# A change to a kernel

A Trainium2 kernel in raw Bass. Each change is traced through the code before it is run; then its result is given, and at the end why.

## The inputs

From the reference program:

~~~python
D_MODEL = 1024
BATCH = 1
SEQ = 2048
DEPTH = 1
HEAD_DIM = 64
A_HEADS = 8
B_HEADS = 8
B_KV_HEADS = 2
IDX_HEADS = 4
IDX_DIM = 64
TOPK_MAX = 256
WINDOW = 128
BLOCK = 128
N_BUCKETS = 32
MAX_DISTANCE = 128
D_FF = 3072
CONV_W = 3
LN_EPS = 1e-5
ALPHA = (2 * DEPTH) ** 0.25
BETA = (8 * DEPTH) ** -0.25
A_Q = A_HEADS * HEAD_DIM
A_KV = HEAD_DIM
IDX_Q = IDX_HEADS * IDX_DIM
IDX_K = IDX_DIM
IDX_W = IDX_HEADS
B_Q = B_HEADS * HEAD_DIM
B_KV = B_KV_HEADS * HEAD_DIM
GATE = 2 * D_MODEL
IN_SIZES = (A_Q, A_KV, A_KV, IDX_Q, IDX_K, IDX_W, B_Q, B_KV, B_KV, GATE)
IN_VALUE_SLOTS = (2, 8)
D_IN = sum(IN_SIZES)
SPLIT_POINTS = tuple(int(c) for c in np.cumsum(IN_SIZES)[:-1])
kernel_name = "hybrid_dsa_swa_sink_gated_deepnorm"
_drawn_inputs = setup_inputs
def setup_inputs(seed: int = 0) -> dict:
    key = jax.random.key(seed)
    ks = jax.random.split(key, 16)
    f32 = jnp.float32
    nrm = lambda k, shape, s: jax.random.normal(k, shape, f32) * s
    col_scale = jnp.concatenate([
        jnp.full((n,), BETA if idx in IN_VALUE_SLOTS else 1.0, f32)
        for idx, n in enumerate(IN_SIZES)])
    return {
        "x": nrm(ks[0], (BATCH, SEQ, D_MODEL), 1.0),
        "w_in": nrm(ks[1], (DEPTH, D_MODEL, D_IN), D_MODEL ** -0.5) * col_scale,
        "w_pa": nrm(ks[2], (DEPTH, A_Q, D_MODEL), A_Q ** -0.5 * BETA),
        "w_pb": nrm(ks[3], (DEPTH, B_Q, D_MODEL), B_Q ** -0.5 * BETA),
        "w_o": nrm(ks[4], (DEPTH, D_MODEL, D_MODEL), D_MODEL ** -0.5 * BETA),
        "attn_sinks": nrm(ks[5], (DEPTH, B_HEADS), 0.5),
        "rel_bias": nrm(ks[6], (N_BUCKETS, A_HEADS + B_HEADS), 0.5),
        "ln1_g": 1.0 + nrm(ks[7], (DEPTH, D_MODEL), 0.02),
        "ln1_b": nrm(ks[8], (DEPTH, D_MODEL), 0.02),
        "w_up": nrm(ks[9], (DEPTH, D_MODEL, 2 * D_FF), D_MODEL ** -0.5 * BETA),
        "conv_w": nrm(ks[10], (DEPTH, CONV_W, 2 * D_FF), CONV_W ** -0.5),
        "conv_b": nrm(ks[11], (DEPTH, 2 * D_FF), 0.02),
        "w_down": nrm(ks[12], (DEPTH, D_FF, D_MODEL), D_FF ** -0.5 * BETA),
        "ln2_g": 1.0 + nrm(ks[13], (DEPTH, D_MODEL), 0.02),
        "ln2_b": nrm(ks[14], (DEPTH, D_MODEL), 0.02),
    }
def setup_inputs(seed=0):
    import zlib
    import numpy as np
    out = dict(_drawn_inputs(seed))
    spreads = {}
    factors = {'w_pa': 4.281,
     'w_pb': 3.557,
     'w_o': 2.741,
     'attn_sinks': 29.528,
     'rel_bias': 7.048,
     'ln1_g': 7.754,
     'ln1_b': 8.184,
     'conv_b': 8.0,
     'ln2_g': 7.512,
     'ln2_b': 7.876}
    for name, (base, spread) in spreads.items():
        noise = np.random.default_rng([zlib.crc32(name.encode()), seed]).standard_normal(out[name].shape)
        drawn = base * np.exp(spread * noise) if base else spread * noise
        out[name] = __import__('jax').numpy.asarray(drawn.astype(out[name].dtype))
    for name, factor in factors.items():
        out[name] = (out[name] * factor).astype(out[name].dtype)
    return out
~~~

## The kernel

This version passes the check below. Parts that the changes do not touch are left out, as marked.

~~~python
from contextlib import ExitStack
import concourse.bass as bass
from concourse import mybir
ALU = mybir.AluOpType
ACT = mybir.ActivationFunctionType
AX = mybir.AxisListType
F32 = mybir.dt.float32
F32R = mybir.dt.float32r
BF16 = mybir.dt.bfloat16
I32 = mybir.dt.int32
P = 128
SEQ, DM, DH = 2048, 1024, 64
NB = SEQ // P
KT = DM // P
HEADS = 8
QW = HEADS * P
# ... lines 17 to 27 left out
CH = 512
NCH = SEQ // CH
BAND = 384
class Stage:
# ... lines 32 to 41 left out
    def sb(self, name, shape, dt):
        return self.ctx.enter_context(self.nc.sbuf_tensor(f"{self.name}_{name}", shape, dt))
    def ps(self, name, shape, dt=F32):
        return self.ctx.enter_context(self.nc.psum_tensor(f"{self.name}_{name}", shape, dt))
    def sem(self, name):
        self.sems.append(self.nc.alloc_semaphore(f"{self.name}_{name}"))
        return self.sems[-1]
    def block(self):
        return self.ctx.enter_context(self.nc.Block())
def f32(ap):
    return ap.bitcast(F32)
def split3(pe, out, ahi, alo, bhi, blo, first, last):
    pe.matmul(out, ahi, bhi, start=first, stop=False)
    pe.matmul(out, ahi, blo, start=False, stop=False)
    return pe.matmul(out, alo, bhi, start=False, stop=last)
def stage_front(nc, xt, w_idx, w_main, rel, onehot, zt, mask, bands, ident):
# ... lines 58 to 64 stand in the diff
        HALF = 10
        tiles = [C_QB + P * i for i in range(22)] + [P * i for i in range(5)]
        NT, RW, RO = len(tiles), 3, 4
        xh = s.sb("xh", [P, 2, KT, CH], F32R)
        early = ExitStack()
        def first(name, shape, dt):
            return early.enter_context(nc.sbuf_tensor(f"frt_{name}", shape, dt))
        xr = first("xr", [P, 2, KT, CH], F32)
        early.close()
        xl = s.sb("xl", [P, 2, KT, CH], F32R)
        wh = s.sb("wh", [P, RW, KT, P], F32R)
        wr = first("wr", [P, RW, KT, P], F32)
        early.close()
        wl = s.sb("wl", [P, RW, KT, P], F32R)
        out = s.sb("out", [P, RO, CH], F32)
        wi = s.sb("wi", [P, NB, IDX_HEADS], F32)
# ... lines 81 to 87 stand in the diff
        il = first("il", [P, KT, WI], F32R)
        ih = first("ih", [P, KT, WI], F32R)
        oh = first("oh", [P, 2, BAND], F32)
        row = first("row", [16, 2, BAND], F32)
        val = first("val", [P, 16], F32)
        wt = first("wt", [IDX_HEADS, CH], F32)
        early.close()
# ... lines 95 to 101 stand in the diff
        rank = s.sb("rank", [P, SEQ], F32)
        junk = s.sb("junk", [P, 2, SEQ], BF16)
# ... lines 104 to 117 stand in the diff
        items = [(l, a) for l in range(last) for a in range(2)]
        for turn in range(2):
            items += [(l, a + 2 * turn) for a in range(2) for l in range(last, NT)]
        items += [(NT + l, a + 2) for l in range(last) for a in range(2)]
        NL, NM = NT + last, len(items)
        x_load = [2 + a for l, a in items]
        final = [max(j for j in range(NM) if items[j][0] == l) for l in range(NL)]
        x_free = {2: None, 3: None, 4: max(j for j in range(NM) if x_load[j] == 2), 5: max(j for j in range(NM) if x_load[j] == 3)}
        plan = [("x", 0, 0), ("iw", 0, 0), ("x", 0, 1), ("iw", 1, 0), ("x", 1, 0), ("x", 1, 1)]
        fill, todo = [], [(j, k) for j in range(NM) for k in range(KT)]
        def columns(c):
            return [("col", c, 8 * t + k) for t in range(3) for k in range(KT)]
        def moves(c):
            return [("move", c, t) for t in range(3)]
        plan += columns(0) + moves(0) + [("tab", 0, 0), ("x", 2, 0), ("x", 2, 1)] + columns(1) + moves(1)
        plan += [("w", 0, 0), ("wt", 0, 0), ("x", 3, 0), ("x", 3, 1)]
        fill = columns(2)
        plan += fill[:2] + [("score", 0, 0)] + fill[2:4] + [("score", 1, 0)] + fill[4:6] + [("wt", 1, 0), ("w", 1, 0)] + fill[6:] + moves(2)
        fill = columns(3)
        for g in range(upto[0], upto[1]):
            plan += [("score", g, 0)] + fill[:3]
            fill = fill[3:]
# ... lines 140 to 146 stand in the diff
            at.append((clock, ("score", g, 0)))
            if g == upto[1] + 1:
                at.append((clock, ("wt", 3, 0)))
            for j, k in todo[:2]:
                clock += 0.69
                at.append((clock, ("main", j, k)))
            todo = todo[2:]
            dclock = max(dclock, clock) + 3.1 * work[g][2] / CH + 0.2
        ends = [0.0] * NM
        for t, (op, j, k) in at:
            if op == "main":
                ends[j] = t
        for j, k in todo:
# ... lines 160 to 183 stand in the diff
        @block.sync
        def _(sp):
            def load_x(i, h):
                a = i % 2
                if i == 2 or i == 3:
                    sp.wait_ge(S["cm"], 3 * (i - 1))
                elif i >= 4:
                    sp.wait_ge(S["mm"], x_free[i] + 1)
                sp.dma_start(xr[:, a, 4 * h:4 * h + 4, :], xt[x_chunk[i], :, 4 * h:4 * h + 4, :]).then_inc(lx[a][h], 16)
            def load_iw(h):
                sp.dma_start(ir[:, 4 * h:4 * h + 4, :], w_idx[:, 4 * h:4 * h + 4, :]).then_inc(S[f"iw{h}"], 16)
            def load_w(l):
                if l >= RW:
                    sp.wait_ge(S["mm"], final[l - RW] + 1)
                sp.dma_start(wr[:, l % RW], w_main[l % NT]).then_inc(S[f"lw{l % RW}"], 16)
            def store(j):
                l, a = items[j]
                r0, c0 = tiles[l % NT], x_chunk[x_load[j]] * CH
                sp.wait_ge(S["ev"], j + 1)
                sp.dma_start(zt[r0:r0 + P, c0:c0 + CH], out[:, j % RO, :]).then_inc(S[f"st{j % RO}"], 16)
# ... lines 204 to 213 left out
            for l in range(RW):
                load_w(l)
            for i in (2, 3):
                load_x(i, 0)
                load_x(i, 1)
            sp.wait_ge(S["tev"], 1)
            for m in range(2):
                sp.dma_start(bands[m], row[:, m, :].rearrange("h (o d) -> h o d", o=1)
                             .broadcast_to([16, P, BAND])).then_inc(S["bst"], 16)
            for op, j, k in plan:
                if op == "lw":
# ... lines 225 to 233 stand in the diff
        @block.gpsimd
        def _(pool):
            pool.memset(tri[:], 0.0).then_inc(S["tri0"], 1)
# ... lines 237 to 242 stand in the diff
            for op, j, k in plan:
                if op == "w":
                    pool.wait_ge(S["whd"], j + 1)
                    pool.tensor_tensor(wl[:, j % RW], wr[:, j % RW], f32(wh[:, j % RW]), ALU.subtract).then_inc(S["wld"], 1)
                elif op == "x" and j >= 4:
                    pool.wait_ge(S["xhp"], 2 * (j - 4) + k + 1)
                    low, high = xl[:, j % 2, 4 * k:4 * k + 4, :], xh[:, j % 2, 4 * k:4 * k + 4, :]
                    pool.tensor_tensor(low, xr[:, j % 2, 4 * k:4 * k + 4, :], f32(high), ALU.subtract).then_inc(S["xlp"], 1)
                elif op == "adjust":
                    pool.wait_ge(S["dv"], dv_turns)
                    pool.tensor_tensor(thr[:], thr[:], neg1[:], ALU.add).then_inc(S["adj"], 1)
                    pool.wait_ge(S["dv"], dv_above)
                    pool.tensor_tensor(thr[:, ND:M], thr[:, ND:M], up1[:, ND:M], ALU.add).then_inc(S["adj"], 1)
                elif op == "keep":
                    w = (blocks[j] + 1) * P
                    pool.wait_ge(S["mkd"], j + 1)
                    pool.dma_start(mask[blocks[j], :, 0:w], scores(j).bitcast(BF16)[:, 0:w]).then_inc(S["stm"], 16)
            pool.wait_ge(S["stm"], 16 * M)
        @block.scalar
        def _(act):
            counts = 0
            for op, j, k in plan:
# ... lines 265 to 268 left out
                elif op == "iw":
                    act.wait_ge(S[f"iw{j}"], 16)
                    act.activation(ih[:, 4 * j:4 * j + 4, :], ir[:, 4 * j:4 * j + 4, :], ACT.Copy).then_inc(S["iwh"], 1)
                elif op == "w":
                    act.wait_ge(S[f"lw{j % RW}"], 16 * (j // RW + 1))
                    act.activation(wh[:, j % RW], wr[:, j % RW], ACT.Copy).then_inc(S["whd"], 1)
                elif op == "move":
                    t, cs = k, slice(j * CH, (j + 1) * CH)
                    act.wait_ge(S["cm"], 3 * j + t + 1)
                    if t < 2:
                        if j >= 2:
                            act.wait_ge(S["dm"], IDX_HEADS * upto[j - 2])
                        act.activation(qst[0:DH, j % 2, 2 * t, :], acc[0:DH, t, :], ACT.Copy)
                        act.activation(qst[0:DH, j % 2, 2 * t + 1, :], acc[DH:P, t, :], ACT.Copy)
                        act.activation(qst[DH:P, j % 2, 2 * t + 1, :], acc[DH:P, t, :], ACT.Copy).then_inc(S["iev"], 1)
                    else:
                        if j:
                            act.wait_ge(S["tr"], j)
                        act.activation(wt[:], acc[DH:DH + IDX_HEADS, t, :], ACT.Copy)
                        act.activation(khh[0:DH, cs], acc[0:DH, t, :], ACT.Copy)
                        act.activation(khh[DH:P, cs], acc[0:DH, t, :], ACT.Copy).then_inc(S["iev"], 1)
                elif op == "score":
                    n, c, w = work[j]
                    for h in range(IDX_HEADS):
                        act.wait_ge(S["dm"], IDX_HEADS * j + h + 1)
# ... lines 294 to 300 stand in the diff
                    act.activation(out[:, j % RO, :], acc[:, j % 4, :], ACT.Copy).then_inc(S["ev"], 1)
                elif op == "turn":
                    act.wait_ge(S["dv"], dv_cand + PER * j)
                    for i in range(ND, M):
                        w = (blocks[i] + 1) * P
                        if counts >= 2:
                            act.wait_ge(S["ac"], counts - 1)
                        act.activation(junk[:, counts % 2, 0:w], scores(i), ACT.Sign, scale=-1.0, bias=cand[:, i:i + 1].bitcast(F32),
                                       accum_out=cnt[:, i:i + 1]).then_inc(S["ac"], 1)
                        counts += 1
        @block.vector
        def _(dve):
            n_dv = 0
            def link(ins):
                nonlocal n_dv
                n_dv += 1
                ins.then_inc(S["dv"], 1)
                return n_dv
            def low_x(i, h):
                a, kk = i % 2, slice(4 * h, 4 * h + 4)
                dve.wait_ge(S["xhd"], 2 * i + h + 1)
                dve.tensor_tensor(xl[:, a, kk, :], xr[:, a, kk, :], f32(xh[:, a, kk, :]), ALU.subtract).then_inc(S["xld"], 1)
            def low_columns(c, t):
                dve.wait_ge(S["iev"], 3 * c + t + 1)
                if t < 2:
                    even, odd = qst[:, c % 2, 2 * t, :], qst[:, c % 2, 2 * t + 1, :]
                    dve.tensor_tensor(even[DH:P], acc[0:DH, t, :], f32(even[0:DH]), ALU.subtract)
# ... lines 328 to 337 stand in the diff
                    dve.wait_ge(S["bst"], 32)
                dve.wait_ge(S["rd"], IDX_HEADS * g + 1)
                dve.tensor_scalar(o, rl[:, 0, 0:w], wi[:, n, 0:1], None, ALU.mult).then_inc(S["dd"], 1)
                for h in range(1, IDX_HEADS):
                    dve.wait_ge(S["rd"], IDX_HEADS * g + h + 1)
                    dve.wait_ge(S["dd"], IDX_HEADS * g + h)
                    dve.scalar_tensor_tensor(o, rl[:, h, 0:w], wi[:, n, h:h + 1], o, ALU.mult, ALU.add).then_inc(S["dd"], 1)
                if c * CH + w == (n + 1) * P:
                    dve.wait_ge(S["dd"], IDX_HEADS * (g + 1))
# ... lines 347 to 360 stand in the diff
                link(dve.tensor_scalar(thr[:], neg1[:], 31, None, ALU.logical_shift_left))
                link(dve.tensor_copy(side[:, 0:ND], step[:, 0:ND]))
                link(dve.tensor_scalar(side[:, ND:M], step[:, ND:M], -1.0, None, ALU.mult))
# ... lines 364 to 370 stand in the diff
                    w = (blocks[i] + 1) * P
                    if i >= 2:
                        dve.wait_ge(S["dv"], n_dv - 1)
                    link(dve.tensor_scalar((gt, eq)[i % 2][:, 0:w], scores(i), cand[:, i:i + 1].bitcast(F32), 0.0,
                                           ALU.is_ge, ALU.add, accum_out=cnt[:, i:i + 1]))
                dve.wait_ge(S["dv"], n_dv)
                dve.wait_ge(S["ac"], NA * (t + 1))
# ... lines 378 to 385 stand in the diff
                for i in range(ND, M):
                    w = (blocks[i] + 1) * P
                    if i >= ND + 2:
                        dve.wait_ge(S["dv"], n_dv - 1)
                    link(dve.tensor_scalar((gt, eq)[i % 2][:, 0:w], scores(i), thr[:, i:i + 1].bitcast(F32), 0.0,
                                           ALU.is_gt, ALU.add, accum_out=cnt[:, i:i + 1]))
                dve.wait_ge(S["dv"], n_dv)
                v = link(dve.scalar_tensor_tensor(up1[:, ND:M], cnt[:, ND:M], TOPK - 0.5, step[:, ND:M], ALU.is_ge, ALU.mult))
                assert v == dv_above
                dve.wait_ge(S["adj"], 2)
            def keep(i):
                w = (blocks[i] + 1) * P
                src, t = scores(i), thr[:, i:i + 1].bitcast(F32)
                link(dve.tensor_scalar(eq[:, 0:w], src, t, None, ALU.is_equal))
                dve.wait_ge(S["dv"], link(dve.tensor_scalar(gt[:, 0:w], src, t, 0.0, ALU.is_gt, ALU.add, accum_out=cnt[:, i:i + 1])))
                link(dve.tensor_scalar(need[:, i:i + 1], cnt[:, i:i + 1], -1.0, float(TOPK), ALU.mult, ALU.add))
                dve.wait_ge(S["dv"], link(dve.tensor_tensor_scan(rank[:, 0:w], eq[:, 0:w], eq[:, 0:w], 0.0, ALU.add, ALU.max)))
                dve.wait_ge(S["dv"], link(dve.scalar_tensor_tensor(sel[:, 0:w], rank[:, 0:w], need[:, i:i + 1], eq[:, 0:w], ALU.is_le, ALU.mult)))
                dve.wait_ge(S["dv"], link(dve.tensor_tensor(sel[:, 0:w], sel[:, 0:w], gt[:, 0:w], ALU.add)))
# ... lines 405 to 409 left out
            dve.wait_ge(S["trid"], 1)
            for op, j, k in plan:
                if op == "x" and j < 4:
                    low_x(j, k)
                elif op == "iw":
                    kk = slice(4 * j, 4 * j + 4)
                    dve.wait_ge(S["iwh"], j + 1)
                    dve.tensor_tensor(il[:, kk, :], ir[:, kk, :], f32(ih[:, kk, :]), ALU.subtract).then_inc(S["iwl"], 1)
                elif op == "tab":
                    dve.wait_ge(S["tab"], 1)
                    dve.tensor_copy(row[:], dots[0:16, 0:2, 0:BAND]).then_inc(S["tev"], 1)
                elif op == "move":
                    low_columns(j, k)
                elif op == "wt":
                    dve.wait_ge(S["tr"], j + 1)
                    dve.tensor_scalar(wi[:, 4 * j:4 * j + 4, :], acc[:, 3, 0:4 * IDX_HEADS].rearrange("p (n h) -> p n h", n=4),
                                      IDX_HEADS ** -0.5 * DH ** -0.5, None, ALU.mult).then_inc(S["wiv"], 1)
                elif op == "score":
                    accumulate(j)
                    if j == len(work) - 1:
                        begin()
                elif op == "turn":
                    turn(j)
                elif op == "adjust":
                    adjust()
                elif op == "keep":
                    keep(j)
        @block.tensor
        def _(pe):
            def column(c, t, k):
# ... lines 440 to 443 left out
                if k == 0 and c:
                    pe.wait_ge(S["iq"], 3 * (c - 1) + t + 1)
                ins = split3(pe, acc[0:w, t, :], ih[:, k, f0:f0 + w], il[:, k, f0:f0 + w], xh[:, c % 2, k, :], xl[:, c % 2, k, :],
                             k == 0, k == KT - 1)
                if k == KT - 1:
                    ins.then_inc(S["cm"], 1)
            def score(g):
                n, c, w = work[g]
                q, n0 = n // 4, n % 4 * P
                pe.wait_ge(S["iq"], 3 * (q + 1))
                if g == 0:
                    pe.wait_ge(S["tev"], 1)
                for h in range(IDX_HEADS):
# ... lines 457 to 463 stand in the diff
                r = l % RW
                if k == 0:
                    pe.wait_ge(S["wld"], l + 1)
                    if x_load[j] < 4:
                        pe.wait_ge(S["xld"], 2 * (x_load[j] + 1))
                    else:
                        pe.wait_ge(S["xlp"], 2 * (x_load[j] - 3))
                    if j < 3:
                        pe.wait_ge(S["iq"], 3 * (NCH - 1) + j + 1)
                    elif j == 3:
# ... lines 474 to 476 left out
                ins = split3(pe, acc[:, j % 4, :], wh[:, r, k, :], wl[:, r, k, :], xh[:, a % 2, k, :], xl[:, a % 2, k, :],
# ... lines 478 to 480 left out
            for op, j, k in plan:
                if op == "col":
                    column(j, k // KT, k % KT)
                elif op == "tab":
                    pe.wait_ge(S["tl"], 48)
                    for m in range(2):
                        ins = pe.matmul(dots[0:16, m, 0:BAND], val[0:65, :], oh[0:65, m, :], start=True, stop=True)
                    ins.then_inc(S["tab"], 1)
                elif op == "wt":
# ... lines 490 to 492 left out
                    for n in range(4):
                        ins = pe.transpose(acc[:, 3, n * IDX_HEADS:(n + 1) * IDX_HEADS], wt[:, n * P:(n + 1) * P],
                                           ident[0:IDX_HEADS, 0:IDX_HEADS])
                    ins.then_inc(S["tr"], 1)
                elif op == "score":
                    score(j)
                elif op == "main":
                    main(j, k)
def stage_attend(nc, kind, zt, mask, bands, sinks, yt, ident):
    with Stage(nc, f"att{kind}") as s:
        KV = 1 + kind
        AHEAD = 1 + kind
        NQ = AHEAD + 1
# ... lines 506 to 508 left out
        khh = s.sb("khh", [P, KV, SEQ], F32R)
        klo = s.sb("klo", [P, KV, SEQ], F32R)
        vhi = s.sb("vhi", [P, KV, NB, P], F32R)
        vlo = s.sb("vlo", [P, KV, NB, P], F32R)
# ... lines 513 to 516 left out
        qst = s.sb("qst", [P, NQ, QW], F32R)
        q2 = s.sb("q2", [P, NQ, QW], F32R)
        PS = 3 - kind
# ... lines 520 to 522 left out
        msk = s.sb("msk", [P, 3, SEQ], BF16) if not kind else None
# ... lines 524 to 530 left out
        dg = s.sb("dg", [P, QW], F32R)
# ... lines 532 to 538 left out
        sq = s.ps("sq", [P, 2, CH])
# ... lines 540 to 543 left out
        S = {n: s.sem(n) for n in names}
# ... lines 545 to 547 left out
        keys = [list(range(max(0, n - 1) if kind else 0, n + 1)) for n in range(NB)]
        if kind:
            tops = [[(h, 0) for h in range(0, HEADS, 2)] for n in range(NB)]
        else:
            tops = [[(h, c) for h in range(HEADS) for c in range(-(-(n + 1) * P // CH))] for n in range(NB)]
# ... lines 553 to 555 left out
        order = [(n, i) for n in range(NB) for i in range(len(keys[n]))]
        plan.append(("logits", 0, 0))
        for g, (n, i) in enumerate(order):
            ahead = n + AHEAD
            if i == 0:
                todo = list(tops[ahead]) if ahead < NB else []
# ... lines 562 to 576 left out
        top_no, bank, before, users = {}, {}, {}, [None, None]
# ... lines 578 to 587 left out
        def _(sp):
# ... lines 589 to 604 left out
            sp.dma_start(snk[:], sinks.rearrange("(o h) -> o h", o=1).broadcast_to([P, HEADS])).then_inc(S["snkl"], 16)
# ... lines 606 to 617 left out
        def _(pool):
            pool.memset(f32(klo[:]), 1.0).then_inc(S["c0"], 1)
# ... lines 620 to 632 left out
            pool.wait_ge(S["sty"], 16 * NB)
        @block.scalar
        def _(act):
            for i in range(KV):
                act.wait_ge(S["ld"], 32 * (i + 1))
                act.activation(khh[:, i, :], flat, ACT.Copy).then_inc(S["rnd"], 1)
# ... lines 639 to 648 left out
            def queries(n):
                act.wait_ge(S[f"lq{n % 2}"], 32 * (n // 2 + 1))
                if n >= NQ:
                    act.wait_ge(S["std"], first_step[n - NQ + 1])
                act.activation(qst[:, n % NQ, :], raw[:, n % 2, :], ACT.Copy, scale=SCALE).then_inc(S["qr"], 1)
                act.activation(q2[0:DH, n % NQ, :], raw[0:DH, n % 2, :], ACT.Copy, scale=SCALE).then_inc(S["qr"], 1)
# ... lines 655 to 667 left out
            for op, n, x in plan:
# ... lines 669 to 672 left out
                elif op == "max":
                    act.wait_ge(S["nm"], n + 1)
                    act.activation(q2[DH:P, n % NQ, :], sq[DH:P].rearrange("p a b -> p (a b)"), ACT.Copy).then_inc(S["q2d"], 1)
        @block.vector
        def _(dve):
            dve.wait_ge(S["c0"], 1)
            for i in range(KV):
                dve.wait_ge(S["rnd"], i + 1)
                dve.tensor_tensor(klo[0:DH, i, :], flat[0:DH], f32(khh[0:DH, i, :]), ALU.subtract).then_inc(S["kdone"], 1)
            for t in range(4):
                src = banks[:, t * CH:(t + 1) * CH].rearrange("p (n c) -> p n c", n=4)
                for g in range(KV):
                    c = g * DH if kind else DH
                    dve.wait_ge(S["tpe"], KV * (t + 1))
                    dve.tensor_tensor(vlo[:, g, 4 * t:4 * t + 4, 0:DH], src[:, :, c:c + DH], f32(vhi[:, g, 4 * t:4 * t + 4, 0:DH]),
                                      ALU.subtract).then_inc(S["vdone"], 1)
            dve.wait_ge(S["rnd"], KV + 1)
            dve.tensor_tensor(blo[:].rearrange("p a b -> p (a b)"), flat, f32(bhi[:].rearrange("p a b -> p (a b)")),
                              ALU.subtract).then_inc(S["bdone"], 1)
# ... lines 692 to 694 left out
            dve.tensor_copy(irep[:].rearrange("p (a b) -> p a b", a=4),
                            ident[:].rearrange("p (a b) -> p a b", a=1).broadcast_to([P, 4, P])).then_inc(S["cst"], 1)
# ... lines 697 to 699 left out
            def link(ins):
                nonlocal links
                links += 1
                ins.then_inc(S["dvl"], 1)
                dve.wait_ge(S["dvl"], links)
            def maxima(n, x):
# ... lines 706 to 721 left out
                dve.tensor_tensor_reduce(junk[:, top_no[(n, x)] % 2, 0:w], sq[:, k, 0:w], m, 1.0, 4 * NEG, ALU.add, ALU.max,
                                         mx[:, h, c:c + 1]).then_inc(S["sqr"], 1)
            def negmax(n):
                dve.wait_ge(S["sqr"], top_end[n])
                if kind:
                    link(dve.tensor_tensor(mm8[:], mm8[:], snk[:], ALU.max))
                else:
                    link(dve.tensor_reduce(mm8[:], mx[:, :, 0:-(-(n + 1) * P // CH)], AX.X, ALU.max))
                if n:
                    dve.wait_ge(S["nm"], n)
                dve.tensor_tensor(dg[:].rearrange("p (h q) -> p h q", h=HEADS),
                                  nid[:].rearrange("p (o q) -> p o q", o=1).broadcast_to([P, HEADS, P]),
                                  mm8[:].rearrange("p (h o) -> p h o", o=1).broadcast_to([P, HEADS, P]),
                                  ALU.mult).then_inc(S["dgd"], 1)
            def low_part(n, i):
                k = first_step[n] + i
                if kind and i == len(keys[n]) - 1:
# ... lines 739 to 741 left out
                    dve.tensor_tensor(aux[DH:P].rearrange("p (h q) -> p h q", h=HEADS),
                                      f32(q2[DH:P, n % NQ, :]).rearrange("p (h q) -> p h q", h=HEADS),
                                      snk[DH:P].rearrange("p (h o) -> p h o", o=1).broadcast_to([DH, HEADS, P]),
# ... lines 745 to 748 left out
                dve.tensor_tensor(plo[:, k % PS, :], pf[:, k % PS, :], f32(phi[:, k % PS, :]), ALU.subtract).then_inc(S["pl"], 1)
# ... lines 750 to 767 left out
            for op, n, x in plan:
                if op == "logits" and n == 0 and x == 0:
                    low_part(0, 0)
                if op == "q":
                    dve.wait_ge(S["qr"], 2 * (n + 1))
                    dve.scalar_tensor_tensor(qst[DH:P, n % NQ, :], raw[DH:P, n % 2, :], SCALE, f32(qst[DH:P, n % NQ, :]),
                                             ALU.mult, ALU.subtract).then_inc(S["qd"], 1)
                elif op == "top":
                    maxima(n, x)
                elif op == "max":
                    negmax(n)
                elif op == "values":
# ... lines 780 to 785 left out
            invert(NB - 1)
        @block.tensor
        def _(pe):
            pe.wait_ge(S["ld"], 32 * KV + 16)
            for t in range(4):
                for b in range(4):
                    n = 4 * t + b
                    last = pe.transpose(banks[:, n * P:(n + 1) * P], flat[:, n * P:(n + 1) * P], ident[:])
                last.then_inc(S["tp"], 1)
# ... lines 795 to 798 left out
            def free(key):
                for prev in before[key]:
                    if prev and prev[0] == "top":
                        pe.wait_ge(S["sqr"], top_no[prev[1:]] + 1)
                    elif prev:
                        pe.wait_ge(S["q2d"], prev[1] + 1)
            def dots(n, x):
                h, c = x
                k = bank[(n, x)]
                free((n, x))
                pe.wait_ge(S["qd"], n + 1)
                if kind:
                    lo = max(0, n - 1) * P
# ... lines 812 to 824 stand in the diff
                        last = pe.matmul(sq[:, k, a - lo:w], idb[:], bq[:, h, off:off + lo + w - a], start=False, stop=True)
                last.then_inc(S["sqd"], 1)
            def spread(n):
                free(n)
                pe.wait_ge(S["dgd"], n + 1)
                for g in range(2):
                    last = pe.matmul(sq[:, g, :], ones[:], dg[:, g * CH:(g + 1) * CH], start=True, stop=True)
                last.then_inc(S["nm"], 1)
            def logits(n, i):
# ... lines 834 to 840 left out
                for g in range(2):
# ... lines 842 to 844 left out
                    pe.matmul(o, khh[:, ks, j * P:(j + 1) * P], qst[:, n % NQ, cols], start=True, stop=False)
                    last = pe.matmul(o, klo[0:DH + 1, ks, j * P:(j + 1) * P], q2[0:DH + 1, n % NQ, cols], start=False,
                                     stop=near is None and not masked)
                    if masked:
                        m = msk[:, n % 3, j * P:(j + 1) * P] if n >= 2 else cm[:, P:2 * P]
                        last = pe.matmul(o, m, irep[:], start=False, stop=near is None)
                    if near is not None:
                        pe.matmul(o, idr[:], bhi[:, near, cols], start=False, stop=False)
                        last = pe.matmul(o, idr[:], blo[:, near, cols], start=False, stop=True)
                last.then_inc(S["std"], 1)
            def values(n, i):
                j = keys[n][i]
                k = first_step[n] + i
                first, final = i == 0, i == len(keys[n]) - 1
                pe.wait_ge(S["ph"], k + 1)
                pe.wait_ge(S["pl"], k + 1)
                if first and n:
                    pe.wait_ge(S["ovr"], 4 * n)
                for g in range(2):
                    cols = slice(g * CH, (g + 1) * CH)
                    v1, v2 = vhi[:, g * kind, j, :], vlo[:, g * kind, j, :]
                    pe.matmul(ov[:, cols], v1, phi[:, k % PS, cols], start=first, stop=False)
                    pe.matmul(ov[:, cols], v1, plo[:, k % PS, cols], start=False, stop=False)
                    last = pe.matmul(ov[:, cols], v2, phi[:, k % PS, cols], start=False, stop=final)
                last.then_inc(S["pv"], 1)
            for op, n, x in plan:
                if op == "top":
                    dots(n, x)
                elif op == "max":
                    spread(n)
                elif op == "logits":
                    logits(n, x)
                elif op == "values":
                    values(n, x)
def stage_merge(nc, x, zt, yt, w_pa, w_pb, w_o, ln_g, ln_b, x1):
    with Stage(nc, "mrg") as s:
        NQ, TQ = 4, CH
# ... lines 882 to 905 left out
        names = ("wl", "wr", "ws", "yld", "yr", "ys", "pld", "pr", "ps", "gl", "sgd", "ab", "mu", "md", "mr", "ms",
                 "xl0", "xl1", "mo", "rd", "dvl", "gbl", "mhd", "pw", "od", "st", "gd")
        S = {n: s.sem(n) for n in names}
        block = s.block()
        @block.sync
        def _(sp):
# ... lines 912 to 922 left out
            for i, v in enumerate((ln_g, ln_b)):
                sp.dma_start(gb[:, i, :], v.broadcast_to([P, DM])).then_inc(S["gbl"], 16)
            for q in range(NQ):
# ... lines 926 to 939 left out
                for t in range(4):
                    v = 4 * q + t
                    if v >= 2:
                        sp.wait_ge(S["rd"], v - 1)
# ... lines 944 to 947 left out
            sp.wait_ge(S["od"], NB)
            sp.dma_start(x1[(NB - 1) * P:NB * P, :], o[:]).then_inc(S["st"], 16)
            sp.wait_ge(S["st"], 16 * NB)
# ... lines 951 to 981 left out
        def _(dve):
            links = 0
            def link(ins):
                nonlocal links
                links += 1
                ins.then_inc(S["dvl"], 1)
                dve.wait_ge(S["dvl"], links)
            def weights(u):
                dve.wait_ge(S["pr"], u + 1)
                dve.tensor_tensor(pl[:, u % 2], pr[:], f32(ph[:, u % 2]), ALU.subtract).then_inc(S["ps"], 1)
            dve.memset(mhalf[:], -0.5).then_inc(S["mhd"], 1)
            dve.wait_ge(S["gbl"], 32)
            for q in range(NQ):
                for a in range(2):
                    dve.wait_ge(S["yr"], 2 * q + a + 1)
                    dve.tensor_tensor(yl[:, a], yr[:, a], f32(yh[:, a]), ALU.subtract).then_inc(S["ys"], 1)
                for m in range(KT):
# ... lines 999 to 1001 left out
                    if q == 0:
                        dve.wait_ge(S["wr"], m + 1)
                        dve.tensor_tensor(wol[:, :, m * P:(m + 1) * P], wor[:], f32(woh[:, :, m * P:(m + 1) * P]),
                                          ALU.subtract).then_inc(S["ws"], 1)
# ... lines 1006 to 1014 left out
                    dve.tensor_tensor(ml[:, m, :], mf[:], f32(mh[:, m, :]), ALU.subtract).then_inc(S["mu"], 2)
                for t in range(4):
# ... lines 1017 to 1019 left out
                    dve.scalar_tensor_tensor(r[:], xr[:, v % 2, :], ALPHA, mix[:, v % 2, :], ALU.mult, ALU.add).then_inc(S["rd"], 1)
                    dve.wait_ge(S["rd"], v + 1)
                    for i in range(2):
                        last = dve.bn_stats(stat[:, i, :], r[:, i * CH:(i + 1) * CH])
# ... lines 1024 to 1040 left out
        def _(pe):
            for q in range(NQ):
                pe.wait_ge(S["ys"], 2 * (q + 1))
                for m in range(KT):
# ... lines 1045 to 1048 left out
                    for a in range(2):
                        for k in range(4):
                            last = split3(pe, pab[:, u % 2, a, :], ph[:, u % 2, a, k, :], pl[:, u % 2, a, k, :], yh[:, a, k, :], yl[:, a, k, :],
                                          k == 0, k == 3)
                    last.then_inc(S["ab"], 1)
# ... lines 1054 to 1056 left out
                for t in range(4):
                    v = 4 * q + t
                    if v >= 2:
                        pe.wait_ge(S["rd"], v - 1)
                    for c in range(2):
                        for k in range(KT):
                            last = split3(pe, mix[:, v % 2, c * CH:(c + 1) * CH], mh[:, k, t * P:(t + 1) * P],
                                          ml[:, k, t * P:(t + 1) * P], woh[:, k, c * CH:(c + 1) * CH],
                                          wol[:, k, c * CH:(c + 1) * CH], k == 0, k == KT - 1)
                    last.then_inc(S["mo"], 1)
def stage_ffn(nc, x1, w_up, conv_w, conv_b, w_down, ln_g, ln_b, ident, out):
    with Stage(nc, "ffn") as s:
        NH, TH = 4, CH
        TB = TH // P
        NS = FT
        G, R = 3, 6
# ... lines 1073 to 1077 left out
        acc = s.sb("acc", [P, 2, TB, DM], F32)
# ... lines 1079 to 1099 left out
        S = {n: s.sem(n) for n in names}
# ... lines 1101 to 1103 left out
        for q in range(NH):
# ... lines 1105 to 1110 left out
            last = [("turn", q + 1, g) for g in range(2 * TB)] if q + 1 < NH else []
            plan += last[:TB] + [("down", q, (NG - 1, 0))] + last[TB:] + [("down", q, (NG - 1, 1))]
        @block.sync
        def _(sp):
            def load_x(q):
                for b in range(TB):
                    r0 = q * TH + b * P
                    sp.dma_start(acc[:, q % 2, b, :], x1[r0:r0 + P, :]).then_inc(ax[q % 2][b], 16)
# ... lines 1119 to 1132 left out
            for i, v in enumerate((ln_g, ln_b)):
                sp.dma_start(gb[:, i, :], v.broadcast_to([P, DM])).then_inc(S["cl"], 16)
# ... lines 1135 to 1138 left out
            for q in range(NH):
                for t in range(NS):
# ... lines 1141 to 1149 left out
                    if q and t < TB:
                        r0 = (q - 1) * TH + t * P
                        sp.wait_ge(S["od"], (q - 1) * TB + t + 1)
                        sp.dma_start(out[r0:r0 + P, :], acc[:, (q - 1) % 2, t, :]).then_inc(S[f"st{(q - 1) % 2}"], 16)
# ... lines 1154 to 1157 left out
            for b in range(TB):
                r0 = (NH - 1) * TH + b * P
                sp.wait_ge(S["od"], (NH - 1) * TB + b + 1)
                sp.dma_start(out[r0:r0 + P, :], acc[:, (NH - 1) % 2, b, :]).then_inc(S[f"st{(NH - 1) % 2}"], 16)
# ... lines 1162 to 1164 left out
        def _(act):
# ... lines 1166 to 1168 left out
            def round_down(p):
                act.wait_ge(S[f"dl{p % 2}"], 16 * (p // 2 + 1))
                if p >= 2:
                    act.wait_ge(S["dm"], TB * (p - 1))
# ... lines 1173 to 1178 left out
            def centre(k, a):
# ... lines 1180 to 1182 left out
                act.activation(c[:, k % 2, a, :], up[:, k % 2, a, :], ACT.Identity, scale=cw[:, 2, a, k % NS:k % NS + 1],
                               bias=cb[:, a, k % NS:k % NS + 1]).then_inc(S["cs"], 1)
            def gate(k):
# ... lines 1186 to 1188 left out
                if k >= R:
                    act.wait_ge(S["dm"], 2 * TB * ((k - R) // G + 1))
# ... lines 1191 to 1208 left out
        def _(dve):
            links = 0
            def link(ins):
                nonlocal links
                links += 1
                ins.then_inc(S["dvl"], 1)
                dve.wait_ge(S["dvl"], links)
            def low_up(k):
# ... lines 1217 to 1219 left out
                dve.tensor_tensor(ul[:, k % 2], ur[:, k % 2], f32(uh[:, k % 2]), ALU.subtract).then_inc(S["uld"], 1)
            def low_down(p):
                dve.wait_ge(S["dhd"], p + 1)
                dve.tensor_tensor(dl[:, p % 2], dr[:, p % 2], f32(dh[:, p % 2]), ALU.subtract).then_inc(S["dsd"], 1)
            def low_x(q, g):
# ... lines 1225 to 1227 left out
                dve.tensor_tensor(xl[:, dst, b * P:(b + 1) * P], up[:, g // 2 % 2, g % 2, :].rearrange("p (j f) -> p j f", j=4),
                                  f32(xh[:, dst, b * P:(b + 1) * P]), ALU.subtract).then_inc(S["xld"], 1)
            def conv(k, a):
# ... lines 1231 to 1233 left out
                dve.wait_ge(S["cs"], 2 * k + a + 1)
# ... lines 1235 to 1242 left out
            def value(k):
# ... lines 1244 to 1248 left out
                dve.tensor_tensor(hl[:, k % R, :], g, f32(hh[:, k % R, :]), ALU.subtract).then_inc(S["hs"], 1)
            def add_down(q, g, ch):
                p = 2 * (q * NG + g) + ch
                for b in range(TB):
                    o = acc[:, q % 2, b, ch * CH:(ch + 1) * CH]
                    dve.wait_ge(S["dm"], TB * p + b + 1)
# ... lines 1255 to 1258 left out
            def moments(q, b):
                dve.wait_ge(S["da"], TB * (2 * (q + 1) * NG - 1) + b + 1)
                for i in range(2):
                    last = dve.bn_stats(stat[:, b, i, :], acc[:, q % 2, b, i * CH:(i + 1) * CH])
# ... lines 1263 to 1304 left out
        def _(pe):
            def turn(q, g):
# ... lines 1307 to 1314 left out
                for j in range(4):
                    kk = 4 * half + j
                    last = pe.transpose(up[:, g // 2 % 2, g % 2, j * P:(j + 1) * P], acc[:, q % 2, b, kk * P:(kk + 1) * P], ident[:])
                last.then_inc(S["tr"], 1)
            def rise(q, t):
# ... lines 1320 to 1323 left out
                for a in range(2):
                    if k >= 2:
                        pe.wait_ge(S["cv"], 2 * (k - 2) + a + 1)
                    for kk in range(KT):
                        last = split3(pe, up[:, k % 2, a, :], uh[:, k % 2, a, kk, :], ul[:, k % 2, a, kk, :],
                                      xh[:, kk, :], xl[:, kk, :], kk == 0, kk == KT - 1)
                    last.then_inc(S["um"], 1)
            def fall(q, g, ch):
# ... lines 1332 to 1335 left out
                for b in range(TB):
                    if p:
                        pe.wait_ge(S["da"], TB * (p - 1) + b + 1)
                    for i in range(G):
                        sl = (G * j + i) % R
                        last = split3(pe, dn[:, b, :], hh[:, sl, b * P:(b + 1) * P], hl[:, sl, b * P:(b + 1) * P],
                                      dh[:, ch, i, :], dl[:, ch, i, :], i == 0, i == G - 1)
                    last.then_inc(S["dm"], 1)
# ... lines 1344 to 1350 left out
def build(nc, x, xt, w_idx, w_main, w_pa, w_pb, w_o, attn_sinks, rel_bias, ln1_g, ln1_b, w_up, conv_w, conv_b, w_down, ln2_g, ln2_b,
# ... lines 1352 to 1357 left out
    with nc.sbuf_tensor("ident", [P, P], F32) as ident, nc.sbuf_tensor("zero", [P, P], F32) as zero:
# ... lines 1359 to 1391 left out
def kernel(**inputs):
# ... lines 1393 to 1398 left out
    for name in _INS:
        a = _np.ascontiguousarray(inputs[name])
        if name == "w_in":
# ... lines 1402 to 1405 left out
            for part, v in parts.items():
                arrays[f"in_{part}_dram"] = _np.ascontiguousarray(v)
                args.append(nc.dram_tensor(f"in_{part}_dram", v.shape, F32, kind="ExternalInput").ap())
# ... lines 1409 to 1412 left out
        args.append(nc.dram_tensor(f"in_{name}_dram", a.shape, _mybir.dt.from_np(a.dtype), kind="ExternalInput").ap())
    arrays["in_onehot_dram"] = _onehot()
    args.append(nc.dram_tensor("in_onehot_dram", (65, 2, BAND), F32, kind="ExternalInput").ap())
# ... lines 1416 to 1419 left out
~~~

## The check

Each version is built for the chip and then run in the instruction-level simulator with its race detector on. The run must end, and the outputs must be finite and agree with the reference within bounds. A version can fail by a data race, a semaphore race, a deadlock, NaN or inf, wrong values, a read of memory that it has not written, or a refusal by the build. The simulator fills memory that was never written with NaN and refuses most reads of bytes that still belong to an earlier tile.

## Change 1, to the kernel above

~~~diff
--- before.py
+++ after.py
@@ -58,7 +58,7 @@
     with Stage(nc, "frt") as s:
         FIRST, NX, TURNS = TOPK // P, 6, 31
         WI = 324
-        blocks = list(range(FIRST, NB))
+        blocks = [2, 3, 5, 6, 7, 8, 9, 10, 11, 4, 12, 13, 14, 15]
         M, NA = len(blocks), 5
         ND = M - NA
         off = [sum((n + 1) * P for n in blocks[:i]) for i in range(M + 1)]
@@ -81,7 +81,7 @@
         tri = s.sb("tri", [P, P], F32)
         thr, cand, okm, neg1, up1 = (s.sb(n, [P, M], I32) for n in ("thr", "cand", "okm", "neg1", "up1"))
         cnt, dif, neg, need, step, side, lim = (s.sb(n, [P, M], F32) for n in ("cnt", "dif", "neg", "need", "step", "side", "lim"))
-        bit = s.sb("bit", [P, 2], I32)
+        bits = s.sb("bits", [P, TURNS], I32)
         sca = s.sb("sca", [P, off[HALF]], F32)
         ir = first("ir", [P, KT, WI], F32)
         early.close()
@@ -95,7 +95,7 @@
         scb = s.sb("scb", [P, off[M] - off[HALF]], F32)
         qst = first("qst", [P, 2, IDX_HEADS, CH], F32R)
         khh = first("khh", [P, SEQ], F32R)
-        klo = first("klo", [DH, SEQ], F32R)
+        klo = first("klo", [P, SEQ], F32R)
         rl = first("rl", [P, IDX_HEADS, CH], F32)
         early.close()
         gt, eq, sel = (s.sb(n, [P, SEQ], BF16) for n in ("gt", "eq", "sel"))
@@ -104,14 +104,14 @@
         acc = s.ps("acc", [P, 4, CH])
         dots = s.ps("dots", [P, IDX_HEADS, CH])
         names = ("iw0", "iw1", "iwh", "iwl", "xhd", "xld", "xhp", "xlp", "cm", "iev", "iq", "tr", "wiv", "oz", "low", "tl",
-                 "tab", "tev", "bst", "tri0", "trid", "limd", "dm", "rd", "dd", "dg", "lw0", "lw1", "lw2", "whd", "wld",
+                 "tab", "tev", "bst", "tri0", "trid", "kz", "limd", "dm", "rd", "dd", "dg", "lw0", "lw1", "lw2", "whd", "wld",
                  "mm", "ev", "st0", "st1", "st2", "st3", "dv", "ac", "adj", "mkd", "stm")
         S = {n: s.sem(n) for n in names}
         lx = [[s.sem(f"lx{a}{h}") for h in range(2)] for a in range(2)]
         block = s.block()
         def scores(i):
             return sca[:, off[i]:off[i + 1]] if i < HALF else scb[:, off[i] - off[HALF]:off[i + 1] - off[HALF]]
-        work = [(n, c, min(CH, (n + 1) * P - c * CH)) for n in blocks for c in range(-(-(n + 1) * P // CH))]
+        work = [(n, c, min(CH, (n + 1) * P - c * CH)) for n in range(FIRST, NB) for c in range(-(-(n + 1) * P // CH))]
         upto = [sum(1 for n, c, w in work if n < 4 * (k + 1)) for k in range(NCH)]
         x_chunk = [0, 1, 2, 3, 0, 1]
         last = NT - RW
@@ -140,7 +140,7 @@
             if g == upto[0] + 1:
                 plan += [("wt", 2, 0), ("w", 2, 0)]
         plan += moves(3)
-        clock, dclock = 90.0, 80.0
+        clock, dclock = 102.0, 102.0
         at = []
         for g in range(upto[1], len(work)):
             clock += 1.9 * work[g][2] / CH
@@ -160,24 +160,26 @@
             clock += 0.685
             at.append((clock, ("main", j, k)))
             ends[j] = clock
+        for j in range(NM):
+            at.append((ends[j] + 4.0, ("evict", j, 0)))
         for l in range(RW, NL):
             at.append((ends[final[l - RW]] + 0.01, ("lw", l, 0)))
-            at.append((ends[final[l - RW]] + 8.0, ("w", l, 0)))
+            at.append((ends[final[l - RW]] + (5.0 if l == NT else 7.0), ("w", l, 0)))
         for i in (4, 5):
             for h in range(2):
                 at.append((ends[x_free[i]] + 0.02, ("lx", i, h)))
                 at.append((ends[x_free[i]] + 9.0 + 2.0 * h, ("x", i, h)))
         start = dclock + 24.0
         for t in range(TURNS):
-            at.append((start + 12.7 * t, ("turn", t, 0)))
-        over = start + 12.7 * TURNS
+            at.append((start + 12.9 * t, ("turn", t, 0)))
+        over = start + 12.9 * TURNS
         at.append((over, ("adjust", 0, 0)))
         for i in range(M):
             over += 2.0 + 0.85 * (blocks[i] + 1)
             at.append((over + 2.0, ("keep", i, 0)))
         plan += [op for t, op in sorted(at, key=lambda z: z[0])]
-        PER = ND + 6
-        dv_base = M + 7
+        PER = ND + 5
+        dv_base = M + 6
         dv_cand = dv_base + 1
         dv_turns = dv_base + PER * TURNS
         dv_above = dv_turns + NA + 1
@@ -225,9 +227,10 @@
                     load_w(j)
                 elif op == "lx":
                     load_x(j, k)
-                elif op == "main" and k == KT - 1 and j:
-                    store(j - 1)
-            store(NM - 1)
+                elif op == "main" and k == KT - 1 and j >= 3:
+                    store(j - 3)
+            for j in range(NM - 3, NM):
+                store(j)
             for r in range(RO):
                 sp.wait_ge(S[f"st{r}"], 16 * (NM // RO))
             sp.wait_ge(S["bst"], 32)
@@ -237,6 +240,9 @@
             pool.wait_ge(S["tri0"], 1)
             pool.affine_select(out=tri[:], in_=tri[:], pattern=[[-1, P]], compare_op=ALU.is_ge, fill=LOW,
                                base=0, channel_multiplier=1).then_inc(S["trid"], 1)
+            pool.memset(f32(klo[:]), 0.0).then_inc(S["kz"], 1)
+            for t in range(TURNS):
+                pool.memset(bits[:, t:t + 1], 1 << (30 - t)).then_inc(S["limd"], 1)
             pool.memset(lim[:, 0:ND], TOPK - 0.5).then_inc(S["limd"], 1)
             for i in range(ND, M):
                 pool.memset(lim[:, i:i + 1], (blocks[i] + 1) * P - 2 * TOPK + 1.5).then_inc(S["limd"], 1)
@@ -294,7 +300,7 @@
                         if j:
                             act.wait_ge(S["dd"], IDX_HEADS * (j - 1) + h + 1)
                         act.activation(rl[:, h, 0:w], dots[:, h, 0:w], ACT.Relu).then_inc(S["rd"], 1)
-                elif op == "main" and k == KT - 1:
+                elif op == "evict":
                     act.wait_ge(S["mm"], j + 1)
                     if j >= RO:
                         act.wait_ge(S[f"st{j % RO}"], 16 * (j // RO))
@@ -328,10 +334,11 @@
                     dve.tensor_tensor(odd[DH:P], acc[DH:P, t, :], f32(odd[DH:P]), ALU.subtract).then_inc(S["iq"], 1)
                 else:
                     cs = slice(c * CH, (c + 1) * CH)
-                    dve.tensor_tensor(klo[:, cs], acc[0:DH, t, :], f32(khh[0:DH, cs]), ALU.subtract).then_inc(S["iq"], 1)
+                    dve.wait_ge(S["kz"], 1)
+                    dve.tensor_tensor(klo[0:DH, cs], acc[0:DH, t, :], f32(khh[0:DH, cs]), ALU.subtract).then_inc(S["iq"], 1)
             def accumulate(g):
                 n, c, w = work[g]
-                o = scores(n - FIRST)[:, c * CH:c * CH + w]
+                o = scores(blocks.index(n))[:, c * CH:c * CH + w]
                 if c == 0:
                     dve.wait_ge(S["wiv"], n // 4 + 1)
                 if n == blocks[HALF] and c == 0:
@@ -347,14 +354,13 @@
                     dve.tensor_tensor(o[:, w - P:w], o[:, w - P:w], tri[:], ALU.add).then_inc(S["dg"], 1)
             def begin():
                 dve.wait_ge(S["dg"], M)
-                dve.wait_ge(S["limd"], NA + 1)
+                dve.wait_ge(S["limd"], NA + 1 + TURNS)
                 for i in range(M):
                     w = (blocks[i] + 1) * P
                     if i >= 2:
                         dve.wait_ge(S["dv"], n_dv - 1)
                     link(dve.tensor_scalar((gt, eq)[i % 2][:, 0:w], scores(i), 0.0, 0.0, ALU.is_ge, ALU.add, accum_out=cnt[:, i:i + 1]))
                 dve.wait_ge(S["dv"], n_dv)
-                link(dve.memset(bit[:, 0:1], 1 << 30))
                 dve.wait_ge(S["dv"], link(dve.tensor_scalar(neg[:], cnt[:], TOPK - 0.5, None, ALU.is_lt)))
                 link(dve.tensor_scalar(step[:], neg[:], -2.0, 1.0, ALU.mult, ALU.add))
                 dve.wait_ge(S["dv"], link(dve.tensor_scalar(neg1[:], neg[:], 1.0, None, ALU.mult)))
@@ -364,7 +370,7 @@
                 dve.wait_ge(S["dv"], n_dv)
                 assert n_dv == dv_base
             def turn(t):
-                v = link(dve.tensor_tensor(cand[:], thr[:], bit[:, 0:1].broadcast_to([P, M]), ALU.bitwise_or))
+                v = link(dve.tensor_tensor(cand[:], thr[:], bits[:, t:t + 1].broadcast_to([P, M]), ALU.bitwise_or))
                 assert v == dv_cand + PER * t
                 dve.wait_ge(S["dv"], v)
                 for i in range(ND):
@@ -378,8 +384,7 @@
                 dve.wait_ge(S["dv"], link(dve.tensor_tensor(dif[:], cnt[:], lim[:], ALU.subtract)))
                 dve.wait_ge(S["dv"], link(dve.tensor_tensor(dif[:], dif[:], side[:], ALU.mult)))
                 dve.wait_ge(S["dv"], link(dve.tensor_scalar(okm[:], dif[:], 0.0, -1.0, ALU.is_lt, ALU.add)))
-                dve.wait_ge(S["dv"], link(dve.scalar_tensor_tensor(thr[:], okm[:], bit[:, 0:1], thr[:], ALU.bitwise_and, ALU.bitwise_or)))
-                dve.wait_ge(S["dv"], link(dve.tensor_scalar(bit[:, 0:1], bit[:, 0:1], 1, None, ALU.logical_shift_right)))
+                dve.wait_ge(S["dv"], link(dve.scalar_tensor_tensor(thr[:], okm[:], bits[:, t:t + 1], thr[:], ALU.bitwise_and, ALU.bitwise_or)))
             def adjust():
                 assert n_dv == dv_turns
                 dve.wait_ge(S["adj"], 1)
@@ -457,7 +462,7 @@
                     if g:
                         pe.wait_ge(S["rd"], IDX_HEADS * (g - 1) + h + 1)
                     pe.matmul(dots[:, h, 0:w], qst[:, q % 2, h, n0:n0 + P], khh[:, c * CH:c * CH + w], start=True, stop=False)
-                    pe.matmul(dots[:, h, 0:w], qst[0:DH, q % 2, h, n0:n0 + P], klo[:, c * CH:c * CH + w],
+                    pe.matmul(dots[:, h, 0:w], qst[:, q % 2, h, n0:n0 + P], klo[:, c * CH:c * CH + w],
                               start=False, stop=True).then_inc(S["dm"], 1)
             def main(j, k):
                 l, a = items[j]
@@ -812,13 +817,13 @@
                     w = (n + 1) * P - lo
                     for e in range(2):
                         o = sq[:, k, 256 * e:256 * e + w]
-                        pe.matmul(o, qst[0:DH, n % NQ, (h + e) * P:(h + e + 1) * P], khh[0:DH, h // 4, lo:lo + w],
+                        pe.matmul(o, qst[:, n % NQ, (h + e) * P:(h + e + 1) * P], khh[:, h // 4, lo:lo + w],
                                   start=True, stop=False)
                         last = pe.matmul(o, idb[:], bq[:, h + e, 256 - w:256], start=False, stop=True)
                 else:
                     lo, w = c * CH, min(CH, (n + 1) * P - c * CH)
                     a = max(lo, (n - 1) * P)
-                    last = pe.matmul(sq[:, k, 0:w], qst[0:DH, n % NQ, h * P:(h + 1) * P], khh[0:DH, 0, lo:lo + w],
+                    last = pe.matmul(sq[:, k, 0:w], qst[:, n % NQ, h * P:(h + 1) * P], khh[:, 0, lo:lo + w],
                                      start=True, stop=a >= lo + w)
                     if a < lo + w:
                         off = a - (n - 1) * P
~~~

### Trace

1. The diff, hunk by hunk.
- `blocks` is permuted: block 4 moves to index 9.
- `bit [P,2]` becomes `bits [P,31]`.
- `klo` grows from DH to P partitions.
- Semaphore `kz` is added, and `work` runs over `range(FIRST, NB)`.
- The model clocks change.
- `evict` is a new plan op at `ends[j] + 4.0`. `w` moves to +5/+7, the turn pitch becomes 12.9, `PER` is `ND + 5` and `dv_base` is `M + 6`.
- SP stores lag by three items.
- Pool zeroes `klo` and fills `bits`, incrementing `kz` and `limd`.
- ScalarE evicts on `evict`.
- VectorE waits for `kz`, writes `klo[0:DH]`, indexes by `blocks.index(n)`, waits for `NA + 1 + TURNS`, and drops its memset and shift.
- `score` and both attend `dots` matmuls contract over 128 partitions.

2. Space in the front stage, per partition. xh and xl are 65536, wh and wl 24576, out 8192, wi 256, tri 512. The I32 set is 280, the F32 set 392, bits 124, sca 38400, scb 29696. The early group is qst 16384 + khh 8192 + klo 8192 + rl 8192 = 40960. The sum is 208924, and ident and zero bring it to 209948. The Trainium skill's SBUF page gives about 208 KiB usable, so about 2,900 bytes remain for padding. `klo` costs nothing extra, since a 64-partition tensor already reserves its bytes on all partitions. `bits` adds 116 bytes. It fits.

3. Does the early memset of `klo` hit live bytes? il, ih, oh, row, val and wt start where sca ends and take 10368 + 10368 + 3072 + 3072 + 64 + 2048 = 28992. `klo` starts at 29696 + 24576 past that point, beyond all of them. The later alias of `klo` is junk: junk covers 20480 to 28672 of the early region, touching khh and klo. ScalarE writes junk only after `dv_cand`, which follows `dve.wait_ge(S["dg"], M)`. That follows every dd, rd and dm, so PE has finished reading. No overlap is live.

4. Who writes `klo[DH:P]` before PE reads it? `pool.memset(f32(klo[:]), 0.0).then_inc(S["kz"], 1)`. VectorE waits `kz >= 1` before its first `klo[0:DH, cs]` write and then increments iq. PE waits `iq >= 3 * (q + 1)`. Memset, VectorE and PE form one chain. Pool needs only tri0, its own increment, so kz cannot stall. The added product is q-low times zero, and q-low is written by `even[DH:P]` and `odd[DH:P]` before iq, so it is finite. The attend stage's `klo` is memset through the same f32 view of an F32R tensor. Values are unchanged.

5. Permutation. Blocks 0..9 of the list are {2,3,5..11,4}, the same set as 2..11, so `off[HALF]` = 75·128 = 9600 as before. `blocks.index(4)` = 9 lies in sca and `blocks[HALF]` = 12 is still the first to write scb, so the `bst` wait still guards the alias. `work` is still ascending, so `upto` is 2, 10, ... and the `wiv` waits agree. Every n gives one dg, 14 = M. Pool's mask store uses `blocks[j]`. Part of `keep` (lines 405 to 409) is left out; its printed part goes through `scores(i)` and `blocks[i]`.

6. Block 4 is now counted by ScalarE's Sign. Its limit is 640 − 512 + 1.5 = 129.5. With G elements at or above the candidate and e equal to it, the sum is 640 − 2G + e, so rejection happens when G < 255.25 + e/2. For e = 1 this is exact. For e ≥ 2 a wrong rejection leaves the threshold one ulp under the tied value, and the `up1` step finds count(gt) ≥ 256 and raises it. The negative branch mirrors this: a wrong accept, then `neg1`, then `up1` = −1.
Could exact zeros (all four Relu heads 0) break it? Every candidate has a bit set, so none equals ±0, and a row whose threshold is 0 rejects all candidates and keeps 0. The smallest candidates are subnormal, so Sign must see them as nonzero. The ScalarE tables page lists subnormals among inputs that matched for the functions tested, without naming Sign. Rows of blocks 12 to 15 with mostly negative weights can meet the same case, so it is not special to block 4, though more of block 4's rows may reach it.

7. Counts on `dv`. begin has 14 counts plus neg, step, neg1, thr, side, side = 20 = M + 6, matching the assert. A turn has cand 1, counts 9, dif, dif, okm, thr = 14 = ND + 5. ScalarE's wait `dv_cand + PER * j` is 21, 35, ..., 441 for j = 30. dv_turns = 20 + 434 = 454. The dropped shift had its own wait, while thr's update keeps one, and the next cand reads only thr and static bits.
`limd` receives 31 + 1 + 5 = 37 = NA + 1 + TURNS. Values 1<<30 down to 1<<0 are powers of two, exact in fp32. Pool may write SBUF int32. begin's wait covers all reads of `bits` and `lim`.

8. Can the evict shift deadlock? NM = 48 + 12 + 48 = 108, and each item takes at least 8 × 0.685 = 5.48 in model time.
- ScalarE must reach `w` l before the evict of the first item using l. For 3 ≤ l ≤ 23 the first use is 2l and the freeing item is 2l − 5. For l = 26 it is 50 against 47, and for l = 27 it is 60 against 57. The smallest gap is 16.4 + 4 against +7 or +5, so w comes first. The w order stays ascending: `ends[57] + 5` precedes `ends[58] + 7`.
- x loads 4 and 5 are freed by items 50 and 53 and first used by 54 and 57. The gap of 21.9 + 4 exceeds 11.

9. Stores. `store(j - 3)` at the end of item j waits for evict j − 3, placed at `ends[j-3] + 4`, earlier in the model. Evict j waits for store j − 4, issued at `ends[j-1]`, also earlier. Trips: store 0 at item 3, evict 4 after it; evict 107 needs store 103, issued at item 106. The tail stores 105, 106, 107. Each slot totals 27 = 108 // 4. PE's wait before reusing a bank for j ≥ 4 is in lines left out; an evict 4 units after item j still precedes item j + 4 by the model, so a wait on `ev` there can be met.

10. Do turns on ScalarE form a cycle with evicts? VectorE's turns need only ScalarE's `ac`; PE's mains need wld, xlp and ev from Pool and ScalarE, and from VectorE only what it raises before its turns, such as xld and iq. VectorE first needs Pool at `adjust`, and Pool's earlier w and x ops depend on ScalarE ops placed earlier. `start = dclock + 24` lies after the last score because dclock takes the max with clock. No cycle.

11. Attend `dots` over 128 partitions. `qst[DH:P]` is rewritten by VectorE as scaled raw minus rounded, then increments qd, and `dots` waits `qd >= n + 1`. `khh[:, i, :]` is written by one activation over all partitions, the one that already supplied 0:DH, and `logits` multiplies the same full operands. The row maximum just becomes nearer the true logit. Reuse of qst is held by `std`, which follows logits n on PE and hence dots n in program order.

12. Weighing. No fault is found. The riskiest new access is PE's read of `klo[DH:P]`, closed by `dve.wait_ge(S["kz"], 1)` ahead of the iq increment. Next is the evict reordering, closed by the gaps in step 8. Remaining doubt is in left-out lines and in the Sign count on block 4's zeros. The forecast is that the version passes.

Verdict before the run: it passes the check (chance of passing: 87 in 100).

### Result

The version passed the check. It also gave the right result on a Trainium2 chip.

## Why change 1 passed

A near version failed with a data race:

~~~text
RaceCondition: Serialization hazard (Pool instruction with Q7 core 4 writing SBUF partitions 64-79 then Pool instruction with Q7 core 0 writing SBUF partitions 64-79): the earlier instruction is Pool instruction #9 and engine Pool is only synchronized with Pool instructions through #8 when the current instruction issues; two Q7 cores both reading, or both writing, the same 16 SBUF partitions at the same time can corrupt data and hang the Pool engine (seen on trn2 hardware). Make the Pool engine wait for the earlier instruction's completion before it issues the current one.
Earlier instruction:
[cut]
~~~

From that version to this one:

~~~diff
--- before.py
+++ after.py
@@ -241,5 +241,5 @@
             pool.affine_select(out=tri[:], in_=tri[:], pattern=[[-1, P]], compare_op=ALU.is_ge, fill=LOW,
                                base=0, channel_multiplier=1).then_inc(S["trid"], 1)
-            pool.memset(f32(klo[DH:P]), 0.0).then_inc(S["kz"], 1)
+            pool.memset(f32(klo[:]), 0.0).then_inc(S["kz"], 1)
             for t in range(TURNS):
                 pool.memset(bits[:, t:t + 1], 1 << (30 - t)).then_inc(S["limd"], 1)
@@ -335,4 +335,5 @@
                 else:
                     cs = slice(c * CH, (c + 1) * CH)
+                    dve.wait_ge(S["kz"], 1)
                     dve.tensor_tensor(klo[0:DH, cs], acc[0:DH, t, :], f32(khh[0:DH, cs]), ALU.subtract).then_inc(S["iq"], 1)
             def accumulate(g):
@@ -458,5 +459,4 @@
                 if g == 0:
                     pe.wait_ge(S["tev"], 1)
-                    pe.wait_ge(S["kz"], 1)
                 for h in range(IDX_HEADS):
                     if g:
~~~

The place that could most easily break is the new Pool memset of `klo`, issued with no wait between `affine_select` on `tri` and the `bits` memsets. In Pool compute instructions, cores are counted from the operand's start partition.

The near version wrote `klo[DH:P]`, which starts at partition 64, so core 0 writes 64-79. `tri[:]` and `bits` start at 0, so there core 4 writes 64-79. The message names core 4 first and core 0 second, so the pair is likely `affine_select`, then the `klo` memset. The rule comes from the message: two cores both reading, or both writing, the same 16 partitions need a wait on the earlier instruction's completion.

Here `pool.memset(f32(klo[:]), 0.0)` starts at 0. Each core stays on its own 16 partitions through all these instructions, so neither the earlier neighbour nor the following `bits` memset crosses cores.

The wider memset also covers `klo[0:DH]`, which VectorE writes. `dve.wait_ge(S["kz"], 1)` before that write keeps the zeros from landing over the low part. PE is then covered through `iq`: its wait for `3 * (q + 1)` includes the increment of the `klo` write, which comes after the `kz` wait, so the separate PE wait could go. The increments for `t < 2` have no such wait before them in their branch.

The trace in hindsight. The forecast was right. Step 4 decided it: it found the chain from memset through `kz` and `iq` to PE, which closes the ordering across engines. It did not ask which Q7 core writes which partitions, although that is where the near version failed; the pass on that point was not earned by a reason. One sentence of step 10 is false as written: VectorE does not first need Pool at `adjust`, since it waits for `trid` before its plan, for `kz` before each `klo` write and for `limd` in `begin`. Pool raises these in its opening instructions, which need only its own `tri0`, so the finding of no cycle stands. The recounted numbers stand: 208924 and 209948 bytes, 37 for `limd`, 20, 14, 441 and 454 on `dv`, 108 items. Step 5 left part of `keep` open and step 9 left PE's bank wait open; both rested on left-out lines. The result settles those, and for the test's inputs the Sign count on block 4 from step 6, in the simulator and on the chip.

To carry over. When a change adds a Pool compute instruction next to others with no completion wait between them, compare the start partitions of their operands and map each core's 16 partitions. If the operand is widened to start at 0, check that every other engine writing the added partitions waits for it.
